# A change to a kernel

A Trainium2 kernel in raw Bass. Each change is traced through the code before it is run; then its result is given, and at the end why.

## The inputs

From the reference program:

~~~python
D_MODEL = 1024
BATCH = 1
SEQ = 256
DEPTH = 1
DEC_BATCH = 8
DEC_SEQ = 4
PAST_LEN = 1024
PAGE_SIZE = 128
M_HEADS = 4
M_DH = D_MODEL // 8
M_WIDTH = M_HEADS * M_DH
M_CHUNK = 64
A_HEADS = 8
A_KV = 2
A_HPG = A_HEADS // A_KV
A_DH = 64
A_WIDTH = A_HEADS * A_DH
CMP_STRIDE = 16
CMP_LEN = 2 * CMP_STRIDE
SEL_LEN = 64
N_SEL = 16
WINDOW = 512
Q_BLOCK = 128
SEL_Q_BLOCK = 64
ROPE_THETA = 500000.0
ROT_DIM = A_DH // 4
ATT_SCALE = A_DH ** -0.5
N_EXPERTS = 32
TOP_K = 4
D_EXPERT = D_MODEL
SWIGLU_LIMIT = 7.0
SWIGLU_ALPHA = 1.702
MOE_BLOCK = 128
EPS = 1e-6
IN_SIZES = (M_WIDTH, M_WIDTH, M_WIDTH, M_WIDTH, M_HEADS, M_HEADS, A_WIDTH, 6 * A_KV * A_DH, 3 * A_HEADS, D_MODEL, D_MODEL)
N_IN = 4 * M_WIDTH + 2 * M_HEADS + A_WIDTH + 6 * A_KV * A_DH + 3 * A_HEADS + 2 * D_MODEL
F_GATE_OFF = 4 * M_WIDTH + M_HEADS
kernel_name = 'hybrid_mlstm_nsa_moe_adaln_step'
~~~

The reference program's inputs, by name, type and shape:

~~~text
x_prompt: float32 [1, 256, 1024]
x_sample: float32 [8, 4, 1024]
cache_nsa_kv: float32 [1, 80, 128, 4, 2, 64]
state_win_kv: float32 [1, 8, 512, 2, 2, 64]
state_mlstm_C: float32 [1, 8, 4, 128, 128]
state_mlstm_n: float32 [1, 8, 4, 128]
state_mlstm_m: float32 [1, 8, 4]
page_table: int32 [8, 8]
c_prompt: float32 [1, 1024]
c_sample: float32 [8, 1024]
w_ada: float32 [1, 1024, 6144]
b_ada: float32 [1, 6144]
g_mix: float32 [1, 1024]
g_ffn: float32 [1, 1024]
w_in: float32 [1, 1024, 5408]
b_in: float32 [1, 5408]
q_norm_g: float32 [1, 64]
k_norm_g: float32 [1, 3, 64]
cmp_pe_k: float32 [1, 32, 64]
cmp_pe_v: float32 [1, 32, 64]
cmp_w_k: float32 [1, 32, 64, 64]
cmp_w_v: float32 [1, 32, 64, 64]
w_up_m: float32 [1, 512, 1024]
w_up_a: float32 [1, 512, 1024]
w_out: float32 [1, 1024, 1024]
w_router: float32 [1, 1024, 32]
b_router: float32 [1, 32]
w_gu: float32 [1, 32, 1024, 2048]
b_gu: float32 [1, 32, 2048]
w_dn: float32 [1, 32, 1024, 1024]
b_dn: float32 [1, 32, 1024]
~~~

## The kernel

This version passes the check below. Parts that the changes do not touch are left out, as marked.

~~~python
import numpy as np
import concourse.bass as bass
from concourse import mybir
from contextlib import ExitStack
F32 = mybir.dt.float32
BF16 = mybir.dt.bfloat16
I32 = mybir.dt.int32
U32 = mybir.dt.uint32
ALU = mybir.AluOpType
ACT = mybir.ActivationFunctionType
AX = mybir.AxisListType
P = 128
D = 1024
SEQ = 256
DB, DT = 8, 4
NTOK = SEQ + DB * DT
TILES = [(0, 128), (128, 128), (256, 32)]
# ... lines 18 to 25 left out
NEXP, TOPK = 32, 4
CAP = 64
OVER = (NTOK * TOPK + NEXP * (CAP - 1)) // CAP - NEXP
# ... lines 29 to 40 left out
def constants():
# ... lines 42 to 52 left out
    ang[:NTOK] = pos[:, None] * inv[None, :]
# ... lines 54 to 76 left out
    combo, j, tt = i // 32, (i % 32) // DT, i % DT
# ... lines 78 to 96 left out
    t["slot"] = np.tile(np.concatenate([np.arange(1, CAP + 1)] * 2), (P, 1))
# ... lines 98 to 110 left out
        self.eng, self.own, self.sem, self.count = eng, own, sem, {}
# ... lines 112 to 116 left out
def program(nc, a, outs):
# ... lines 118 to 122 left out
    with ctx:
# ... lines 124 to 126 left out
        def sem(name):
            if name not in names:
                names[name] = ctx.enter_context(nc.semaphore(name))
            return names[name]
        mod_dram = nc.dram_tensor("mod_rows", [1 + DB * DT, 6 * D], F32).ap()
# ... lines 132 to 157 left out
        hT = take(8, NTOK)
        qT = take(HPG, NTOK)
        qrT = take(HPG, NTOK)
        kselT = take(NTOK)
        kwinT = take(NTOK)
        oT = take(4, NTOK)
        hmT = take(MH, NTOK)
# ... lines 165 to 168 left out
        mq = take(8, NTOK)
# ... lines 170 to 192 left out
        def barrier(eng, who):
            n = barriers[who] = barriers.get(who, 0) + 1
            eng.drain().then_inc(sem("stage_left"), 1)
            eng.wait_ge(sem("stage_left"), 5 * n)
# ... lines 197 to 207 left out
        def chunk_of(tag):
            kind, n = tag[0:2]
            if kind == "ada":
                rows = slice(tag[2] * 512, tag[2] * 512 + 512)
# ... lines 212 to 222 left out
        chunk_at = {c[0]: n for n, c in enumerate(chunks)}
# ... lines 224 to 240 left out
        gi, gf, gb, ga_, gM, gnd, gml = (take(NTOK) for _ in range(7))
        gtmp = take(NTOK)
# ... lines 243 to 245 left out
        moT = take(MH, NTOK)
# ... lines 247 to 303 left out
        gffn = arena[:, mq.offset + 4 * NTOK:mq.offset + 4 * NTOK + D]
        at[0] = ARENA - 16 * NTOK
        gT = take(16, NTOK)
        mod = arena[:, gT.offset:gT.offset + 4 * D]
        KEPT = ARENA - 16 * NTOK - 348
# ... lines 309 to 315 left out
        assert at[0] <= ARENA - 16 * NTOK, at[0]
# ... lines 317 to 363 left out
        def bc(v, n):
            return v.partition_broadcast(n)
# ... lines 366 to 369 left out
        small = [(rows85[0:8, :], cols_of(0, 8)), (rows85[8:12, :], cols_of(1536, 4)),
# ... lines 371 to 376 left out
                 (gffn[0:9, :], bc(A["g_ffn"][0], 9)),
                 (mod[0:9, :], bc(A["b_ada"][0][2 * D:], 9))]
        row_bias = [(rowbias[:, 0:512], bc(b_in[1024:1536], P)), (rowbias[:, 512:ZN], bc(b_in[2048:3360], P))]
        further = [(C[:, NEAR:], A["tables"][:, NEAR:])]
        for kind, name in enumerate(("cmp_w_k", "cmp_w_v")):
# ... lines 382 to 391 left out
        merged = gT[:, 0:8, :]
        at[0] = BASE
        squares = take(D)
        h2 = take(3, D)
        scale2 = take(2, D)
        shift2 = take(2, D)
# ... lines 398 to 403 stand in the diff
        at[0] = w2.offset
        gate1 = take(2, D)
        assert at[0] <= BASE
        at[0] = 5 * WORDS
        bparts = take(3, D, dt=BF16)
        assert at[0] <= oT.offset
        mixed = arena[:, 38400 - 512:38400]
        assert h2T.offset + 8 * NTOK <= 38400 - 512
# ... lines 412 to 437 left out
        at[0] = gT.offset + 8 * NTOK
# ... lines 439 to 447 left out
        xT = take(8, CAP)
        gbuf = take(512)
        sgb = take(512)
        ub = take(512)
        assert at[0] <= h2.offset, at[0]
        at[0] = after_small
        actT = take(4, 2 * CAP)
        yb = take(512)
        oh = take(3, CAP)
        goh = take(3, 2 * CAP)
        GT = take(NTOK)
        bsel_gu = take(CAP, dt=BF16)
        bsel_dn = take(CAP, dt=BF16)
        ohb = take(3, CAP, dt=BF16)
# ... lines 462 to 464 left out
        assert at[0] <= gT.offset + 8 * NTOK
# ... lines 466 to 469 left out
        rests = [squares, arena[:, gbuf.offset:gbuf.offset + D], x[:, 2, :]]
        sample_mid = ub.bitcast(BF16)
        cb = arena[:, scale2.offset:scale2.offset + D].rearrange("p (a b) -> p a b", a=2)
        fin = arena[:, scale2.offset:scale2.offset + 3 * D].rearrange("p (a b) -> p a b", a=3)
        ROUNDS_OVER = -(-NTOK // CAP) - 1
        def ebank(k):
            return (bank_v + bank_s)[k]
        block = ctx.enter_context(nc.Block())
        def pe_late(pe, mm, tr, col_chunk, used):
            w = weights(pe, ("up_a", 0))
            for m in range(8):
                b = fill(pe, "v", ("up_a", m))
                for t in range(4):
                    last = mm(b[:, 0:NTOK], w[:, t, m * P:(m + 1) * P], oT[:, t, :], t == 0, t == 3)
# ... lines 484 to 498 left out
            def turn_rows(k, half):
# ... lines 500 to 503 left out
                for j in range(4):
                    last = tr(b[:, j * n:(j + 1) * n], h2[0:n, i, (4 * half + j) * P:(4 * half + j + 1) * P])
# ... lines 506 to 547 left out
            def beside(bank, half):
                return ebank(bank)[half * CAP:(half + 1) * CAP, :]
            def first_gather():
                pe.wait_ge(sem("spread_ready"), 1)
                for i, (o, n) in enumerate(TILES):
# ... lines 553 to 555 left out
            def gather(count):
                pe.wait_ge(sem("spread_ready"), count)
                pe.wait_ge(sem("parts_ready"), 3)
                for i, parts in enumerate((first_parts, second_parts)):
# ... lines 560 to 565 left out
            def turn(bank, rows, per):
                for j in range(4):
                    c = j // per * per * P + j % per
                    last = tr(ebank(bank)[:, j * P:(j + 1) * P], rows[:, c:c + (P - 1) * per + 1:per])
                return last
            def combine(bank, i):
                o, n = TILES[i]
                if i == 2:
                    for p0, half, c0 in SAMPLE_QUARTERS:
                        hp = slice(half * CAP, (half + 1) * CAP)
                        last = mm(ebank(bank)[p0:p0 + 32, 0:256], GT[hp, o:o + n], yb[hp, c0:c0 + 256], True, True)
                    return last
                for half in range(2):
                    hp = slice(half * CAP, (half + 1) * CAP)
                    last = mm(ebank(bank + half)[0:n, :], GT[hp, o:o + n], yb[hp, :], True, True)
                return last
            def pe_block(e):
# ... lines 583 to 600 left out
                pe.wait_ge(sem("y_drained"), e + 1)
# ... lines 602 to 605 left out
                pe.wait_ge(sem("spread_turned"), e + 1)
                pe.wait_ge(sem("sum_drained"), 3 * e + 1)
                pe.sem_inc(sem("sum_seen"), 1)
                combine(2, 2).then_inc(sem("sum_filled"), 1)
                pe.wait_ge(sem("act_ready"), e + 1)
                turn(6, ub, 4).then_inc(sem("act_turning"), 1)
                pe.wait_ge(sem("rows_copied"), e + 2)
# ... lines 613 to 618 stand in the diff
                        for half in range(2):
                            last = mm(beside(4, half), actT[:, j, c * CAP:(c + 1) * CAP], w[:, j, half * 512:half * 512 + 512],
                                      False, c == 1 and j == 3)
                        if c == 0 and j % 2:
                            i = j // 2
# ... lines 624 to 633 stand in the diff
            for i, (o, n) in enumerate(TILES):
                last = mm(b[:, 0:NEXP], K("ones", n), picked[0:n, i, :], i == 0, i == 2)
# ... lines 636 to 645 stand in the diff
                between(done)
                turn(r, 1)
                between(done)
                compress(r, 0)
                compress(r, 1)
                norm(r)
# ... lines 652 to 671 left out
                    between(r)
                    between(r)
        def blocks(eng, body, first=0):
            with eng.Fori(first, NEXP) as e:
                body(e)
            n = eng.value_load(over_n[0:1, 0:1], min_val=0, max_val=OVER)
# ... lines 678 to 683 stand in the diff
                v(ve.memset(t_.rearrange("p a b -> p (a b)"), 0.0))
            for m in range(8):
                b = got(("up_a", m))
                tt(gT[:, 8 + m, :], b[:, 0:NTOK], gT[:, 8 + m, :], mul, VD)
                tt(merged[:, m, :], gT[:, m, :], gT[:, 8 + m, :], add, "merged_ready")
            def bias_part(k):
# ... lines 690 to 695 left out
            def residual(i, half):
                o, n = TILES[i]
                hs = slice(half * 512, half * 512 + 512)
                b = got(("mix", half, i))
                if i < 2:
                    tt(mixed[0:n, :], b[0:n, :], gate1[0:n, 0, hs], mul, VD)
# ... lines 702 to 705 left out
                tt(x[0:n, i, hs], x[0:n, i, hs], mixed[0:n, :], add, "x_mixed")
                tt(h2[0:n, i, hs], x[0:n, i, hs], scale2[0:n, i // 2, hs], mul)
            def rows2(k):
# ... lines 709 to 712 left out
                for half in range(2):
                    hs = slice(half * 512, (half + 1) * 512)
                    stt(h2[0:n, i, hs], h2[0:n, i, hs], ss2[0:n, i:i + 1], shift2[0:n, i // 2, hs], mul, add, "h2_rows")
# ... lines 716 to 743 left out
            for p0, half, c0 in SAMPLE_QUARTERS:
                copy(xq[p0:p0 + 32, :], x[0:32, 2, half * 512 + c0:half * 512 + c0 + 256])
            for t_ in (yb, GT, ohx):
# ... lines 747 to 758 left out
            for i, (o, n) in enumerate(TILES):
                ts(ss2[0:n, i:i + 1], m8[0:n, i, 0:1], -1.0, mul, name="top_negated")
            placed(2)
            def spread_rows(dst, e):
                return ve.tensor_tensor(dst, K("slot", P, 0, CAP).unsqueeze(1).to_broadcast([P, 3, CAP]),
                                        slot_of_tok[:, :, bass.ds(e, 1)].to_broadcast([P, 3, CAP]), ALU.is_equal)
            def gated_rows(e):
                for i in range(3):
                    last = ve.scalar_tensor_tensor(out=goh[:, i, :], in0=K("slot"), scalar=slot_of_tok[:, i, bass.ds(e, 1)],
                                                   in1=gate_of_tok[:, i, bass.ds(e, 1)].to_broadcast([P, 2 * CAP]),
# ... lines 769 to 775 left out
            for name in ("gu_drained", "y_drained", "sum_drained"):
                ve.nop().then_inc(sem(name), 1)
            def select(dst, e):
                return ve.tensor_scalar(dst[0:96, :], ohx[0:96, bass.ds(e, 1)].to_broadcast([96, CAP]), 1.0, None, mul)
# ... lines 780 to 783 left out
            for i, (o, n) in enumerate(TILES):
                tt(EL[0:n, i, :], EL[0:n, i, :], picked[0:n, i, :], mul)
            red(ssa[:, 0:3], EL, add)
            for i, (o, n) in enumerate(TILES):
                recip(ssa[0:n, i:i + 1], ssa[0:n, i:i + 1])
                ts(G0[0:n, i, :], EL[0:n, i, :], ssa[0:n, i:i + 1], mul)
            v(gated_rows(0), "gated_ready")
            o3 = lambda t_: t_.rearrange("p (b e) -> p b e", b=OVER)
            full = [P, OVER, NEXP]
            def over_blocks():
                ts(ov, cnt, float(CAP), ALU.is_gt)
                for j in range(2, ROUNDS_OVER + 1):
                    ts(ovs, cnt, float(CAP * j), ALU.is_gt)
# ... lines 797 to 805 left out
            def over_experts():
# ... lines 807 to 813 left out
                ts(rnd64, rnd64, float(CAP), mul, float(CAP), add)
# ... lines 815 to 821 left out
            for i, (o, n) in enumerate(TILES):
# ... lines 823 to 825 left out
            for i, (o, n) in enumerate(TILES):
# ... lines 827 to 832 left out
            def ve_block(e):
                ve.wait_ge(sem("gate_filled"), e + 1)
                ve.tensor_scalar(gbuf, ebank(0)[:, :], 7.0, None, mn).then_inc(sem("g_ready"), 1)
# ... lines 836 to 839 left out
                ve.tensor_scalar(ub, ebank(1)[:, :], 7.0, -7.0, mn, mx).then_inc(sem("gu_drained"), 1)
                ve.wait_ge(sem("gu_product"), e + 1)
                ve.wait_ge(sem("gu_drained"), e + 2)
                ve.scalar_tensor_tensor(out=ub, in0=ub, scalar=1.0, in1=sgb, op0=add, op1=mul).then_inc(sem("act_ready"), 1)
# ... lines 844 to 846 left out
                for k, i in enumerate(ORDER):
                    o, n = TILES[i]
                    ve.wait_ge(sem("sum_filled"), 3 * e + k + 1)
                    if i == 2:
                        ve.tensor_tensor(cb[:, 0, 0:256], ebank(2)[:, 0:256], gate2q, mul).then_inc(sem("sum_drained"), 1)
                        ve.wait_ge(sem("sum_drained"), 3 * e + k + 2)
                        ve.tensor_tensor(xq, xq, cb[:, 0, 0:256], add).then_inc(sem("sum_added"), 1)
                        ve.wait_ge(sem("sum_added"), 3 * e + k + 1)
                        continue
                    for half in range(2):
                        ins = ve.tensor_tensor(cb[0:n, half, :], ebank(2 + half)[0:n, :], gate2[0:n, i // 2, half * 512:half * 512 + 512], mul)
                    ins.then_inc(sem("sum_drained"), 1)
                    ve.wait_ge(sem("sum_drained"), 3 * e + k + 2)
                    for half in range(2):
                        hs = slice(half * 512, half * 512 + 512)
                        ins = ve.tensor_tensor(x[0:n, i, hs], x[0:n, i, hs], cb[0:n, half, :], add)
                    ins.then_inc(sem("sum_added"), 1)
                    ve.wait_ge(sem("sum_added"), 3 * e + k + 1)
                ve.wait_ge(sem("dn_filled"), 2 * e + 1)
# ... lines 866 to 872 stand in the diff
            over_experts()
# ... lines 874 to 890 stand in the diff
            def rms2(k):
                i = ORDER[k]
                n = TILES[i][1]
                if k < 2:
                    se.wait_ge(sem("x_mixed"), k + 3)
                    act(squares[0:n, :], x[0:n, i, :], ACT.Square, accum_out=ss2[0:n, i:i + 1])
                    act(ss2[0:n, i:i + 1], ss2[0:n, i:i + 1], ACT.Sqrt, "rms", bias=K("eps", n), scale=1.0 / D)
                    return
                se.wait_ge(sem("x_mixed"), 2 * k + 1)
                act(squares[0:n, 0:512], x[0:n, i, 0:512], ACT.Square, accum_out=ssa[0:n, 3:4])
                act(ssa[0:n, 3:4], ssa[0:n, 3:4], ACT.Identity, bias=K("eps", n), scale=1.0 / D)
                se.wait_ge(sem("x_mixed"), 2 * k + 2)
                act(squares[0:n, 512:], x[0:n, i, 512:], ACT.Square, accum_out=ss2[0:n, i:i + 1])
                act(ss2[0:n, i:i + 1], ss2[0:n, i:i + 1], ACT.Sqrt, "rms", bias=ssa[0:n, 3:4], scale=1.0 / D)
            def rows2_turned(k):
                i = ORDER[k]
                o, n = TILES[i]
                for half in range(2):
                    b = got(("h2T", i, half))
                    act(h2T[:, 4 * half:4 * half + 4, o:o + n], b[:, 0:4 * n].rearrange("p (j n) -> p j n", j=4), ACT.Copy, SD)
# ... lines 911 to 916 left out
            se.nop().then_inc(sem("spread_turned"), 1)
            def rows_copy(count):
                se.wait_ge(sem("rows_filled"), count)
                se.activation(xr[:, :], ebank(5)[:, :], ACT.Copy).then_inc(sem("rows_copied"), 1)
            def rows_turned(count):
                se.wait_ge(sem("rows_turning"), count)
                se.activation(xT.rearrange("p (h j) s -> p j h s", h=2), ebank(7).rearrange("p (j h s) -> p j h s", j=4, h=2),
                              ACT.Copy).then_inc(sem("rows_turned"), 1)
            rows_copy(1)
            rows_turned(1)
            for i, (o, n) in enumerate(TILES):
# ... lines 928 to 930 left out
            for i, (o, n) in enumerate(TILES):
                hi = (first_parts[:, 0, :], second_parts[:, 0, :], sample_parts)[i]
                act(hi[0:n, :], h2[0:n, i, :], ACT.Copy, "high_parts")
            for i, (o, n) in enumerate(TILES):
                se.wait_ge(sem("rest_ready"), i + 1)
                if i == 2:
                    act(sample_mid[0:n, :], rests[i][0:n, :], ACT.Copy)
                mid = (first_parts[:, 1, :], second_parts[:, 1, :], sample_parts[32:64, :])[i]
                act(mid, rests[i][0:n, :], ACT.Copy, "middle_parts")
            def se_block(e):
                se.wait_ge(sem("g_ready"), e + 1)
                se.activation(sgb, gbuf, ACT.Sigmoid, scale=1.702).then_inc(sem("sigmoid_ready"), 1)
                rows_copy(e + 2)
# ... lines 944 to 955 stand in the diff
                dma(dst[0:DB * DT, 1, :], mod_dram[1:1 + DB * DT, part * D:(part + 1) * D], name)
                dma(dst[:, 0, :], bc(mod_dram[0, part * D:(part + 1) * D], P), name)
            mod_rows(gate1, 2, "gate1_rows")
            for i, (o, n) in enumerate(TILES):
                src = A["x_prompt"][0][o:o + n] if i < 2 else A["x_sample"].rearrange("b t d -> (b t) d")
                dma(x[0:n, i, :], src, "x_again")
            dma(brow[0:32, :], A["b_gu"][0][:, 0:D], "bias_loaded")
            dma(brow[32:64, :], A["b_gu"][0][:, D:2 * D], "bias_loaded")
            dma(brow[64:96, :], A["b_dn"][0], "bias_loaded")
            mod_rows(scale2, 4, "scale2_rows")
            mod_rows(shift2, 3, "scale2_rows")
            dma(wr, A["w_router"][0].rearrange("(t p) e -> p t e", p=P), "router_loaded")
            dma(brt, bc(A["b_router"][0], P), "router_loaded")
            pool.wait_ge(sem("bias_parts"), 1)
            for k in range(3):
                for j in range(3):
# ... lines 972 to 985 stand in the diff
            def load_chunk(k, e):
                if k < 4:
                    src = wg[bass.ds(e, 1), k * 256:(k + 1) * 256, :]
                else:
                    src = wd[bass.ds(e, 1), (k - 4) * 512:(k - 3) * 512, :]
                sp.dma_start(eslots[k], src.rearrange("o (p t) n -> p (o t n)", p=P)).then_inc(sem(f"expert_weights_{k}"), 16)
# ... lines 992 to 1003 left out
            def reload(e1, expert):
                for k in range(6):
                    if k < 4:
                        sp.wait_ge(sem("gu_filled"), 4 * e1 - 3 + k)
                    else:
                        sp.wait_ge(sem("dn_filled"), 2 * e1 + (k - 5))
                    load_chunk(k, expert)
            with sp.Fori(1, NEXP) as e:
                reload(e, e)
            sp.wait_ge(sem("over_known"), 1)
            n = sp.value_load(over_n[0:1, 0:1], min_val=0, max_val=OVER)
            with sp.If(n > 0):
# ... lines 1016 to 1031 stand in the diff
            sp.wait_ge(sem("output_stored"), 16 * 8)
            barrier(sp, "sp")
        @block.tensor
        def _(pe):
            def mm(out, l, r, first, last):
                return pe.matmul(out, l, r, start=first, stop=last)
            def tr(out, in_):
                n = in_.shape[0]
                return pe.transpose(out, in_, ident[0:n, 0:n])
# ... lines 1041 to 1045 left out
            for t in range(8):
                last = tr(b[:, t * 9:t * 9 + 9], crow[0:9, t * P:(t + 1) * P])
            filled("v", last)
            for i, (o, n) in enumerate(TILES):
                pe.wait_ge(sem("x_normed"), i + 1)
                for half in range(2):
                    b = fill(pe, "s", ("hT", i, half))
                    for j in range(4):
                        last = tr(b[:, j * n:(j + 1) * n], x[0:n, i, (4 * half + j) * P:(4 * half + j + 1) * P])
# ... lines 1055 to 1071 left out
            def ada_turn(part):
                after(pe, "v", ("ada", part))
                b = fill(pe, "v", ("adaT", part))
                for a_ in range(2):
                    last = tr(b[:, a_ * P:(a_ + 1) * P], quarters_of[:, part, a_ * P:(a_ + 1) * P])
# ... lines 1077 to 1081 left out
            filled("s", tr(b[:, 0:85], rows85[0:85, :]))
# ... lines 1083 to 1089 left out
            def row_chunk(c):
                w_ = ROW_CHUNKS[c][1]
                w = weights(pe, ("row", c))
                for i, (o, n) in enumerate(TILES):
                    b = fill(pe, "v", ("row", c, i))
                    for t in range(8):
# ... lines 1096 to 1099 left out
                        else:
                            for j, (c0, cw) in enumerate(quarters(w_)):
# ... lines 1102 to 1104 left out
            def col_group(c, m):
# ... lines 1106 to 1108 left out
                for t in range(8):
                    last = mm(b[:, 0:NTOK], cur["col"][:, t, m * P:(m + 1) * P], hT[:, t, :], t == 0, t == 7)
# ... lines 1111 to 1120 left out
            def turn_tile(i):
                o, n = TILES[i]
                pe.wait_ge(sem("q_rows"), i + 1)
                for name, src in (("q", qn), ("qr", qr)):
                    b = fill(pe, "s", (name, i))
                    for j in range(4):
                        last = tr(b[:, j * n:(j + 1) * n], src[0:n, i % 2, j * P:(j + 1) * P])
# ... lines 1128 to 1130 left out
                tr(b[:, 0:n], kvrows(i, n, 2))
                filled("s", tr(b[:, n:2 * n], kvrows(i, n, 4)))
            def prompt_out(i):
                pe.wait_ge(sem("cmp_probs"), i + 1)
                b = fill(pe, "s", ("pc", i))
                filled("s", tr(b[:, 0:P], sc_c[:, i, :]))
# ... lines 1137 to 1148 left out
            for name, c in (("gi", ZI), ("gf", ZF)):
                b = fill(pe, "v", name)
                for i, (o, n) in enumerate(TILES):
                    last = tr(b[0:4, o:o + n], ze(i, n, c, 4))
# ... lines 1153 to 1162 left out
            for kp in range(4):
                c = (kp % 2) * 512 + (kp // 2) * P
                last = tr(b[:, kp * P:(kp + 1) * P], pair[:, c:c + P])
# ... lines 1166 to 1178 left out
            filled("v", tr(b[:, 0:P], vc_heads.rearrange("p h n -> p (h n)")))
# ... lines 1180 to 1182 left out
            for i in range(2):
                for g in range(2):
                    b = fill(pe, "v", ("cs", i, g))
                    gp = slice(g * DH, (g + 1) * DH)
# ... lines 1187 to 1198 left out
            filled("v", tr(b[:, 0:32], n0r[0:32, :]))
# ... lines 1200 to 1202 left out
            for i, (o, n) in enumerate(TILES):
                tr(b[0:n, i * 4:i * 4 + 4], ga_[0:4, o:o + n])
                tr(b[0:n, 12 + i * 4:16 + i * 4], gnd[0:4, o:o + n])
            tr(b[0:32, 24:28], gws[0:4, :])
            tr(b[0:32, 28:32], gwi[0:4, :])
            filled("v", tr(b[0:8, 32:36], gwc[0:4, :]))
# ... lines 1209 to 1213 left out
            for h in range(MH):
                q_, k_ = mq[:, h, :], mq[:, 4 + h, :]
                b = fill(pe, "v", ("krow", h))
                for i, (o, n) in enumerate(TILES):
                    last = tr(b[0:n, o:o + P], k_[:, o:o + n])
                filled("v", last)
                b = fill(pe, "v", ("M", h))
                filled("v", mm(b[:, 0:NTOK], K("head_row", 4, h * P, (h + 1) * P), gM[0:4, :], True, True))
# ... lines 1222 to 1227 left out
                for half in range(2):
                    b = fill(pe, "s", ("CT", h, half))
                    for j in range(4):
                        bb = half * 4 + j
                        last = tr(b[:, j * P:(j + 1) * P], C0h[:, h % 2, bb * P:(bb + 1) * P])
# ... lines 1233 to 1237 left out
                v_ = [ze(i, n, ZV + h * MD, MD) for i, (o, n) in enumerate(TILES)]
# ... lines 1239 to 1277 left out
                for i, (o, n) in enumerate(TILES):
                    last = tr(b[:, o:o + n], hrw[0:n, h % 2, o:o + P])
                filled("v", last)
                gate_groups(HEAD_GATES[h][4])
            def scores(u):
# ... lines 1283 to 1286 left out
                gp = slice(g * DH, (g + 1) * DH)
# ... lines 1288 to 1291 left out
            def turned(u):
# ... lines 1293 to 1296 left out
                for m in range(2 * nt):
                    last = tr(b[:, m * P:(m + 1) * P], Su[:, u % 2, m * P:(m + 1) * P])
# ... lines 1299 to 1319 left out
            barrier(pe, "pe")
# ... lines 1321 to 1338 left out
            def keys(r, quads):
                tv = rows_of(r)
                for q4 in quads:
                    b = fill(pe, "s", ("ks", r, q4))
                    for q in range(4):
                        m, par = (4 * q4 + q) // 2, q % 2
                        last = tr(b[:, q * P:(q + 1) * P], tv[m][:, par, 2 * P:3 * P])
# ... lines 1346 to 1352 left out
            def window(r):
                pe.wait_ge(sem(f"win_rows_{r % 2}"), 32 * (r // 2 + 1))
                for q2 in range(2):
                    b = fill(pe, "s", ("kw", r, q2))
                    for q in range(4):
                        last = tr(b[:, q * P:(q + 1) * P], wns[r % 2][:, q2, q, 0:P])
# ... lines 1359 to 1366 left out
            def rows(r):
                pe.wait_ge(sem("vc_shifted"), r + 1)
                b = fill(pe, "v", ("vc_rows", r))
                for b2 in range(2):
                    last = tr(b[0:NC_S, b2 * P:(b2 + 1) * P], vc2[:, b2, 0:NC_S])
                filled("v", last)
            def four(tag, width, lhs, rhs):
                b = fill(pe, "v", tag)
                for c in range(4):
                    b2, g = c // 2, c % 2
                    gp = slice(g * DH, (g + 1) * DH)
# ... lines 1378 to 1380 left out
            def up(r, count):
                if r < 3:
                    return
                for _ in range(count):
# ... lines 1385 to 1388 left out
                    for t in range(4):
                        last = mm(b[:, 0:NTOK], cur["up"][:, t, m * P:(m + 1) * P], hmT[:, t, :], t == 0, t == 3)
# ... lines 1391 to 1401 left out
            def pick(r):
# ... lines 1403 to 1406 left out
                filled("s", tr(b[0:NC_S, 0:P], pnrm[:, 0:NC_S]))
# ... lines 1408 to 1412 left out
            def recent(r):
# ... lines 1414 to 1421 left out
                for t in range(4):
                    last = tr(b[:, t * P:(t + 1) * P], Sw[:, t * P:(t + 1) * P])
                filled("s", last)
                b = fill(pe, "s", ("PTv", r))
                filled("s", tr(b[0:32, 0:P], Sw[:, 512:544]))
# ... lines 1427 to 1438 left out
            def select(r):
                tv = rows_of(r)
                for half in range(2):
                    pe.wait_ge(sem("sel_probs"), 2 * r + half + 1)
                    b = fill(pe, "s", ("PTs", r, half))
                    for t in range(4):
                        last = tr(b[:, t * P:(t + 1) * P], Ss[:, (half * 4 + t) * P:(half * 4 + t + 1) * P])
                    filled("s", last)
                b = fill(pe, "s", ("PTn", r))
                filled("s", tr(b[0:32, 0:P], Ss[:, 1024:1056]))
# ... lines 1449 to 1467 left out
            for r in range(4):
                last = tr(b[0:DH, r * P:(r + 1) * P], orow[:, r, :])
            filled("v", last)
            pe.wait_ge(sem("prompt_out"), 1)
            for i in range(2):
                b = fill(pe, "s", ("oT", i))
                for t in range(4):
                    last = tr(b[:, t * P:(t + 1) * P], ob[:, i, t * P:(t + 1) * P])
                filled("s", last)
            barrier(pe, "pe")
            pe_late(pe, mm, tr, col_chunk, used)
        def store_state(eng, dma, h):
            eng.wait_ge(sem("new_state"), h + 1)
            dma(C_prompt[0][0, h], Cpr[:, h % 2, :], f"state_stored_{h % 2}")
            dma(C_sample[0][:, h].rearrange("b v k -> v b k"), C0h[:, h % 2, :].rearrange("p (b k) -> p b k", b=DB), f"state_stored_{h % 2}")
        @block.vector
        def _(ve):
# ... lines 1485 to 1487 left out
            def tt(out, p, q, op, name=None):
                v(ve.tensor_tensor(out, p, q, op), name)
# ... lines 1490 to 1513 left out
            for i, (o, n) in enumerate(TILES):
# ... lines 1515 to 1517 left out
            def ada_part(part):
                b = got(("ada", part))
                for j in range(4):
                    cs = slice((part - 2) * D + j * 256, (part - 2) * D + (j + 1) * 256)
                    tt(mod[0:9, cs], b[32 * j:32 * j + 9, 0:256], mod[0:9, cs], add, VD if j == 3 else None)
            def row_chunk(c):
                _, w_, zc = ROW_CHUNKS[c]
                for i, (o, n) in enumerate(TILES):
# ... lines 1526 to 1530 left out
                    for j, (c0, cw) in enumerate(parts):
# ... lines 1532 to 1549 left out
            for half in range(2):
                hs = slice(4 * half, 4 * half + 4)
                for t in (4 * half, 4 * half + 2):
                    ts(hT[:, t, 0:SEQ], hT[:, t, 0:SEQ], smod[:, 0, t, 0:1], mul, smod[:, 1, t, 0:1], add)
                hs_ = hT[:, hs, SEQ:NTOK].rearrange("p t (b d) -> p t b d", d=DT)
                tt(hs_, hs_, smod[:, 0, hs, 1:9].unsqueeze(3).to_broadcast([P, 4, DB, DT]), mul)
                tt(hs_, hs_, smod[:, 1, hs, 1:9].unsqueeze(3).to_broadcast([P, 4, DB, DT]), add, "h_even")
# ... lines 1557 to 1621 left out
            copy(gi[0:4, :], b[0:4, 0:NTOK], VD)
            b = got("gf")
            copy(gf[0:4, :], b[0:4, 0:NTOK], VD)
# ... lines 1625 to 1709 left out
            for i, (o, n) in enumerate(TILES):
# ... lines 1711 to 1717 left out
            for h in range(MH):
# ... lines 1719 to 1731 left out
                for i, (nc_, dc, n) in enumerate(((0, 128, P), (129, 257, P), (258, 386, 32))):
# ... lines 1733 to 1748 left out
                hs = hrw[0:32, hb, 256:384]
                stt(hs, b[0:32, 0:128], wiT[0:32, h:h + 1], hs, mul, add, VD)
# ... lines 1751 to 1755 left out
                ts(hs, hs, d_, mul)
# ... lines 1757 to 1780 left out
                tt(hmT[:, h, :], b[:, 0:NTOK], moT[:, h, :], mul, VD)
            def masked(u):
                br, i, g, jp = UNITS[u]
                nk, ub = (i + 1) * P, u % 2
                b = got(("sc", u))
                m0 = CC["causal"][1] - nk
                s3 = Su[:, ub, 0:2 * nk].rearrange("p (h n) -> p h n", h=2)
# ... lines 1788 to 1810 left out
            barrier(ve, "ve")
# ... lines 1812 to 1824 left out
            def compress(r, kind):
# ... lines 1826 to 1833 left out
                for g in range(2):
                    gb_ = slice(g * P, (g + 1) * P)
# ... lines 1836 to 1879 left out
            def spans(r):
# ... lines 1881 to 1889 left out
                for half in range(2):
                    for m in range(2):
                        cs = slice(m * 256, (m + 1) * 256)
# ... lines 1893 to 1896 left out
            def up(r, count):
                if r == 3:
                    for _ in range(count):
                        m = next(up_steps)
                        b = got(("up_m", m))
                        tt(gT[:, m, :], b[:, 0:NTOK], gT[:, m, :], mul, VD)
# ... lines 1903 to 1930 left out
            barrier(ve, "ve")
            ve_late(ve, v, got, copy, tt, ts, stt, red, recip)
        @block.scalar
        def _(se):
            s = Steps(se, "scalar_step", sem)
            def act(out, in_, f, name=None, **kw):
                s(se.activation(out, in_, f, **kw), name)
# ... lines 1938 to 1943 left out
            for i, (o, n) in enumerate(TILES):
                act(sqs[0:n, :], x[0:n, i, :], ACT.Square, accum_out=ssum[0:n, i:i + 1])
                act(ssum[0:n, i:i + 1], ssum[0:n, i:i + 1], ACT.Sqrt, "rms", bias=K("eps", n), scale=1.0 / D)
            for i, (o, n) in enumerate(TILES):
                for half in range(2):
                    b = got(("hT", i, half))
                    act(hT[:, 4 * half:4 * half + 4, o:o + n], b[:, 0:4 * n].rearrange("p (j n) -> p j n", j=4), ACT.Copy, SD)
            b = got("cols")
            act(mix_cols.rearrange("p a b -> p (a b)"), b[:, 61:85], ACT.Copy, "cols_ready")
            act(colT[:, 0:61], b[:, 0:61], ACT.Copy, SD)
            act(colT[:, 4:8], colT[:, 4:8], ACT.Copy, scale=MD ** -0.5)
            se.wait_ge(sem("prompt_cleared"), 1)
            act(cTp[:, :, 2, 0:16], colT[:, 29:61].rearrange("p (k l) -> p k l", k=2), ACT.Copy)
# ... lines 1957 to 1960 left out
            def col_group(c, m):
                b = got(("col", c, m))
                k = c * 4 + m
                act(mq[:, k, :], b[:, 0:NTOK], ACT.Identity, SD, bias=colT[:, k:k + 1], scale=MD ** -0.5 if c else 1.0)
            groups = iter(GATE_GROUPS)
            def gate_groups(count):
                for _ in range(count):
# ... lines 1968 to 1971 left out
                    act(dst, b[:, 0:NTOK], ACT.Sigmoid, SD, bias=colT[:, k:k + 1])
# ... lines 1973 to 1975 left out
            def turned_tile(i):
                o, n = TILES[i]
                for name, dst in (("q", qT), ("qr", qrT)):
                    b = got((name, i))
                    act(dst[:, :, o:o + n], b[:, 0:4 * n].rearrange("p (j n) -> p j n", j=4), ACT.Copy, SD)
                b = got(("k", i))
                act(kselT[:, o:o + n], b[:, 0:n], ACT.Copy)
                act(kwinT[:, o:o + n], b[:, n:2 * n], ACT.Copy, SD)
            def prompt_probs(i):
                b = got(("pc", i))
                act(ptc[:, i, :], b[:, 0:P], ACT.Copy, SD)
# ... lines 1987 to 2000 left out
            for i, (o, n) in enumerate(TILES):
# ... lines 2002 to 2004 left out
            for kind in range(2):
                for g in range(2):
                    for par in range(2):
                        c = (2 * kind + par) * P
                        act(cTp[par * DH:(par + 1) * DH, kind, g, :], b[g * DH:(g + 1) * DH, c:c + P], ACT.Copy,
# ... lines 2010 to 2029 left out
            for h in range(MH):
# ... lines 2031 to 2036 left out
                for half in range(2):
                    b = got(("CT", h, half))
                    act(CTh[:, hb, half * 512:(half + 1) * 512], b[:, :], ACT.Copy, SD)
                gate_groups(sum(HEAD_GATES[h][1:]))
            assert next(groups, None) is None
            def exps(u):
                br, i, g, jp = UNITS[u]
                nk, ub, us = (i + 1) * P, u % 2, u % 4
                se.wait_ge(sem("score_max"), u + 1)
                for hh in range(2):
                    act(Su[:, ub, hh * nk:(hh + 1) * nk], Su[:, ub, hh * nk:(hh + 1) * nk], ACT.Exp, "probs",
                        bias=stat[:, us, 8 + hh:9 + hh], scale=SCALE, accum_out=stat[:, us, 12 + hh:13 + hh])
            turned_steps, exp_steps = iter(range(len(UNITS) + 2)), iter(range(len(UNITS) + 2))
            def unit_turned():
                u = next(turned_steps, len(UNITS) + 2) - 1
                if 0 <= u < len(UNITS):
                    w = 2 * (UNITS[u][1] + 1) * P
                    b = got(("pt", u))
                    act(PTu[:, u % 2, 0:w], b[:, 0:w], ACT.Copy, SD)
# ... lines 2056 to 2059 left out
            barrier(se, "se")
            def turn(r, part):
                for m2 in (2 * part, 2 * part + 1):
                    b = got(("cT", r, 1, m2))
                    for g in range(2):
                        act(cTs[1][:, g, :, m2 * 32:(m2 + 1) * 32], b[:, g * 256:(g + 1) * 256].rearrange("p (s u) -> p u s", u=8),
                            ACT.Copy, SD if g else None)
# ... lines 2067 to 2072 left out
            def keys(r, quads):
                for q4 in quads:
                    b = got(("ks", r, q4))
                    act(ksT[:, q4 // 2, (q4 % 2) * 512:(q4 % 2) * 512 + 512], b[:, :], ACT.Copy, SD)
# ... lines 2077 to 2079 left out
            def window(r):
                for q2 in range(2):
                    b = got(("kw", r, q2))
                    act(kwT[:, q2, :], b[:, :], ACT.Copy, SD)
# ... lines 2084 to 2096 left out
            def pick(r):
                b = got(("PTc", r))
                act(PTc[0:NC_S, :], b[0:NC_S, 0:P], ACT.Copy, SD)
            def recent(r):
                b = got(("PTw", r))
                act(PTw[:, 0:4, :], b[:, :].rearrange("p (t n) -> p t n", t=4), ACT.Copy, SD)
                b = got(("PTv", r))
                act(PTw[0:32, 4, :], b[0:32, 0:P], ACT.Copy, SD)
                for half, hi in ((0, 512), (1, 1056)):
                    cs = slice(512 * half, hi)
                    after(se, "v", ("sc_s", r, half))
                    act(Ss[:, cs], Ss[:, cs], ACT.Exp, "sel_probs", bias=st4[:, 1:2], scale=SCALE, accum_out=st4[:, 5 + 2 * half:6 + 2 * half])
            def select(r):
                for half in range(2):
                    b = got(("PTs", r, half))
                    act(PTs[:, 4 * half:4 * half + 4, :], b[:, :].rearrange("p (t n) -> p t n", t=4), ACT.Copy, SD)
                b = got(("PTn", r))
                act(PTs[0:32, 8, :], b[0:32, 0:P], ACT.Copy, SD)
# ... lines 2115 to 2118 left out
            for i in range(2):
                b = got(("oT", i))
                act(oT[:, :, i * P:(i + 1) * P], b[:, :].rearrange("p (t n) -> p t n", t=4), ACT.Copy, SD)
            barrier(se, "se")
            se_late(se, act, got)
        @block.gpsimd
        def _(pool):
            def dma(out, in_, name, tiny=False):
                pool.dma_start(out, in_, allow_slow_non_contiguous=tiny).then_inc(sem(name), 16)
# ... lines 2128 to 2133 left out
            def window_rows(r):
                for b2 in range(2):
                    dma(wns[r % 2][:, b2, :, :], A["state_win_kv"][0][2 * r + b2].rearrange("(c p) a g d -> p c (a g d)", p=P),
# ... lines 2137 to 2191 left out
            barrier(pool, "pool")
            pool_late(pool, dma)
        @block.sync
        def _(sp):
# ... lines 2196 to 2240 left out
            barrier(sp, "sp")
# ... lines 2242 to 2248 left out
            barrier(sp, "sp")
# ... lines 2250 to 2270 left out
~~~

## The check

Each version is built for the chip and then run in the instruction-level simulator with its race detector on. The run must end, and the outputs must be finite and agree with the reference within bounds. A version can fail by a data race, a semaphore race, a deadlock, NaN or inf, wrong values, a read of memory that it has not written, or a refusal by the build. The simulator fills memory that was never written with NaN and refuses most reads of bytes that still belong to an earlier tile.

## Change 1, to the kernel above

~~~diff
--- before.py
+++ after.py
@@ -398,6 +398,7 @@
         h2T = take(8, NTOK)
         assert at[0] <= 38400
         gate2 = arena[:, h2T.offset:h2T.offset + 2 * D].rearrange("p (a b) -> p a b", a=2)
+        gate2y = gate2[:, 1, 0:512]
         gate2q, xq = (arena[:, shift2.offset + D + n * 256:shift2.offset + D + (n + 1) * 256] for n in range(2))
         SAMPLE_QUARTERS = [(32 * c, c // 2, (c % 2) * 256) for c in range(4)]
         brow = arena[:, h2T.offset:h2T.offset + D]
@@ -613,6 +614,11 @@
                 turn(7, xr, 2).then_inc(sem("rows_turning"), 1)
                 pe.wait_ge(sem("act_turned"), e + 1)
                 for c in range(2):
+                    if c == 1:
+                        pe.wait_ge(sem("gated_ready"), e + 1)
+                        for i, (o, n) in enumerate(TILES):
+                            last = tr(ebank(6)[:, o:o + n], goh[0:n, i, :])
+                        last.then_inc(sem("spread_turning"), 1)
                     pe.wait_ge(sem(f"expert_weights_{4 + c}"), 16 * e + 16)
                     w = W[4 + c].rearrange("p (t n) -> p t n", t=4)
                     for j in range(4):
@@ -624,10 +630,6 @@
                             pe.wait_ge(sem("sum_drained"), 3 * e + i + 2)
                             combine(2, i).then_inc(sem("sum_filled"), 1)
                     last.then_inc(sem("dn_filled"), 1)
-                pe.wait_ge(sem("gated_ready"), e + 1)
-                for i, (o, n) in enumerate(TILES):
-                    last = tr(ebank(6)[:, o:o + n], goh[0:n, i, :])
-                last.then_inc(sem("spread_turning"), 1)
             pe.wait_ge(sem("bias_placed"), 16 * 9)
             first_gather()
             b = fill(pe, "v", "count")
@@ -636,10 +638,19 @@
             filled("v", last)
             pe.wait_ge(sem("rows_copied"), 1)
             turn(7, xr, 2).then_inc(sem("rows_turning"), 1)
-            blocks(pe, pe_block)
-            barrier(pe, "pe")
-            for i in range(3):
-                combine(2 * i, i).then_inc(sem("tail_filled"), 1)
+            done = blocks(pe, pe_block)
+            pe.wait_ge(sem("spread_turned"), done + 1)
+            pe.wait_ge(sem("sum_drained"), 3 * done + 1)
+            pe.sem_inc(sem("sum_seen"), 1)
+            pe.wait_ge(sem("y_gated"), 1)
+            for i in range(2):
+                o, n = TILES[i]
+                for half in range(2):
+                    hp = slice(half * CAP, (half + 1) * CAP)
+                    mm(ebank(2 * i + half)[0:n, :], GT[hp, o:o + n], ub[hp, :], True, True).then_inc(sem("tail_filled"), 1)
+            pe.wait_ge(sem("y_drained"), done + 1)
+            pe.sem_inc(sem("sum_seen"), 1)
+            combine(5, 2).then_inc(sem("tail_filled"), 1)
             barrier(pe, "pe")
         def rounds(turn, near, compress, norm, rows, score, pick, spans, recent, recent_out, select, between):
             def front(r, done):
@@ -678,6 +689,7 @@
             with eng.If(n > 0):
                 with eng.Fori(NEXP, NEXP + n) as e:
                     body(e)
+            return NEXP + n
         def ve_late(ve, v, got, copy, tt, ts, stt, red, recip):
             VD, add, mul, sub, mx, mn = "v_drained", ALU.add, ALU.mult, ALU.subtract, ALU.max, ALU.min
             for t_ in (EL, slot_of_tok, gate_of_tok):
@@ -866,7 +878,7 @@
                 select(bsel_dn, e + 1).then_inc(sem("dn_bias_ready"), 1)
                 ve.wait_ge(sem("spread_turning"), e + 1)
                 gated_rows(e + 1).then_inc(sem("gated_ready"), 1)
-            ve.wait_ge(sem("gate2_rows"), 16 * 5)
+            ve.wait_ge(sem("gate2_rows"), 16 * 7)
             ve_block(0)
             over_blocks()
             ve_block(1)
@@ -874,17 +886,16 @@
             for i in range(3):
                 ve_block(2 + i)
                 over_rows(i)
-            blocks(ve, ve_block, 5)
-            barrier(ve, "ve")
-            for i, (o, n) in enumerate(TILES[0:2]):
-                ve.wait_ge(sem("tail_filled"), i + 1)
-                for half in range(2):
-                    hs = slice(half * 512, half * 512 + 512)
-                    tt(fin[0:n, i, hs], ebank(2 * i + half)[0:n, :], gate2[0:n, 0, hs], mul, "y_gated")
-            tt(fin[:, 1, 512:], fin[:, 1, 512:], x[:, 1, 512:], add, "y_rows_late")
-            ve.wait_ge(sem("tail_filled"), 3)
-            tt(fin[:, 2, 0:256], ebank(4)[:, 0:256], gate2q, mul)
-            tt(fin[:, 2, 0:256], fin[:, 2, 0:256], xq, add, "y_rows_late")
+            done = blocks(ve, ve_block, 5)
+            ve.wait_ge(sem("dn_filled"), 2 * done)
+            ve.tensor_tensor(ub, ebank(4)[:, :], gate2y, mul).then_inc(sem("y_gated"), 1)
+            for i, half in ((0, 1), (1, 0), (1, 1)):
+                hs = slice(half * 512, half * 512 + 512)
+                ve.wait_ge(sem("tail_filled"), 2 * i + half + 1)
+                tt(fin[:, i, hs], ebank(2 * i + half)[:, :], x[:, i, hs], add, "y_rows")
+            ve.wait_ge(sem("tail_filled"), 5)
+            tt(fin[:, 2, 0:256], ebank(5)[:, 0:256], gate2q, mul)
+            tt(fin[:, 2, 0:256], fin[:, 2, 0:256], xq, add, "y_rows")
             barrier(ve, "ve")
         def se_late(se, act, got):
             SD = "s_drained"
@@ -944,12 +955,13 @@
                 se.wait_ge(sem("act_turning"), e + 1)
                 se.activation(actT.rearrange("p j s -> p (j s)"), ebank(6)[:, :], ACT.Copy).then_inc(sem("act_turned"), 1)
                 rows_turned(e + 2)
+                se.wait_ge(sem("spread_turning"), e + 1)
+                se.activation(GT[:, :], ebank(6)[:, 0:NTOK], ACT.Copy).then_inc(sem("spread_turned"), 1)
                 se.wait_ge(sem("dn_filled"), 2 * e + 2)
                 se.activation(yb[:, :], ebank(4)[:, :], ACT.Copy).then_inc(sem("y_drained"), 1)
-                se.wait_ge(sem("spread_turning"), e + 1)
-                se.activation(GT[:, :], ebank(6)[:, 0:NTOK], ACT.Copy).then_inc(sem("spread_turned"), 1)
             blocks(se, se_block)
-            barrier(se, "se")
+            se.wait_ge(sem("tail_filled"), 1)
+            act(squares[:, 0:512], ebank(0)[:, :], ACT.Copy, "first_rows")
             barrier(se, "se")
         def pool_late(pool, dma):
             def mod_rows(dst, part, name):
@@ -972,14 +984,14 @@
                     dma(bias3[32 * k:32 * k + 32, j * D:(j + 1) * D], bparts[32 * j:32 * j + 32, k, :], "bias_placed")
             pool.wait_ge(sem("v_filled"), tags["v"].index(("router", 1)) + 1)
             dma(gate2[:, 0, :], bc(mod_dram[0, 5 * D:6 * D], P), "gate2_rows")
+            for half in range(2):
+                c = 5 * D + half * 512
+                dma(gate2y[half * CAP:(half + 1) * CAP, :], bc(mod_dram[0, c:c + 512], CAP), "gate2_rows")
             for p0, half, c0 in SAMPLE_QUARTERS:
                 c = 5 * D + half * 512 + c0
                 dma(gate2q[p0:p0 + 32, :], mod_dram[1:1 + DB * DT, c:c + 256], "gate2_rows")
-            barrier(pool, "pool")
-            for i, half in ((0, 0), (0, 1), (1, 0)):
-                hs = slice(half * 512, half * 512 + 512)
-                pool.wait_ge(sem("y_gated"), 2 * i + half + 1)
-                pool.tensor_tensor(fin[:, i, hs], fin[:, i, hs], x[:, i, hs], ALU.add).then_inc(sem("y_rows"), 1)
+            pool.wait_ge(sem("first_rows"), 1)
+            pool.tensor_tensor(fin[:, 0, 0:512], squares[:, 0:512], x[:, 0, 0:512], ALU.add).then_inc(sem("y_rows_first"), 1)
             barrier(pool, "pool")
         def sp_late(sp):
             wg, wd = A["w_gu"][0], A["w_dn"][0]
@@ -1016,16 +1028,15 @@
                 with sp.Fori(0, n) as b:
                     expert = sp.value_load(over_e[0:1, bass.ds(b, 1)], min_val=0, max_val=NEXP - 1)
                     reload(NEXP + b, expert)
-            barrier(sp, "sp")
-            for i, half in ((0, 0), (0, 1), (1, 0), (1, 1)):
+            for k, (i, half) in enumerate(((0, 1), (0, 0), (1, 0), (1, 1))):
                 o, n = TILES[i]
                 hs = slice(half * 512, half * 512 + 512)
-                if (i, half) == (1, 1):
-                    sp.wait_ge(sem("y_rows_late"), 1)
+                if (i, half) == (0, 0):
+                    sp.wait_ge(sem("y_rows_first"), 1)
                 else:
-                    sp.wait_ge(sem("y_rows"), 2 * i + half + 1)
+                    sp.wait_ge(sem("y_rows"), 2 * i + half)
                 sp.dma_start(y_prompt[0][o:o + n, hs], fin[0:n, i, hs]).then_inc(sem("output_stored"), 16)
-            sp.wait_ge(sem("y_rows_late"), 2)
+            sp.wait_ge(sem("y_rows"), 4)
             for p0, half, c0 in SAMPLE_QUARTERS:
                 c = half * 512 + c0
                 sp.dma_start(y_sample.rearrange("b t d -> (b t) d")[:, c:c + 256], fin[p0:p0 + 32, 2, 0:256]).then_inc(sem("output_stored"), 16)
~~~

### Trace

1. Hunks in order.
 - `gate2y = gate2[:, 1, 0:512]`: a view inside the h2T region.
 - `pe_block`: the three transposes of `goh` into `ebank(6)`, with their `gated_ready` wait and `spread_turning` increment, move from the block's end to between c=0 and c=1.
 - PE tail: barrier removed. Four matmuls of `GT` by `ub` go into banks 0 to 3, then `combine(5, 2)`; `tail_filled` reaches 5.
 - `blocks` returns `NEXP + n`.
 - VE: `gate2_rows` wait becomes 16*7; the tail computes `ub = ebank(4) * gate2y`, then adds x to banks 1, 2, 3, then handles bank 5.
 - SE: the `GT` copy comes before the `yb` copy; the tail copies `ebank(0)` to `squares`.
 - Pool: two `gate2y` DMAs, and one add into `fin[:, 0, 0:512]`.
 - SP: barrier removed, new store order and waits.

2. `gate2y`. The h2T region holds 8*288 = 2304 words and `gate2` needs 2048. `gate2y` is words 1024 to 1535 of it. The visible readers of `gate2` index `i // 2` with i < 2, so row 1 had no visible reader. The DMAs follow the `("router", 1)` wait, as the old `gate2[:, 0, :]` DMA does. Rows 0-63 get gate columns 0-511 and rows 64-127 get columns 512-1023. There are 1+2+4 = 7 DMAs, matching `16 * 7`. Closed.

3. Does the earlier transpose overwrite something live in bank 6? The last user is `turn(6, ub, 4)`, copied out by SE under `act_turned`. PE has `pe.wait_ge(sem("act_turned"), e + 1)` before the c loop. The next block's `turn(6, ...)` follows `spread_turned >= (e+1)+1`. The bank 4 accumulation is interleaved with bank 6 only, so its has_written bits stay. Closed.

4. Is `GT` overwritten while a combine still reads it? In block e, `combine(2, 2)` and `combine(2, 0..1)` (c=0, j=1 and j=3) read the previous `GT`. The transposes are issued after them at c=1. The Trainium skill's TensorE page says matmuls complete in program order, so `spread_turning` e+1 implies that those reads ended. For `yb`, SE waits for `dn_filled` 2e+2, which is later still. Closed.

5. Does a cycle appear? Block 0: `gated_ready` is 1 from `v(gated_rows(0), "gated_ready")`; PE passes and increments `spread_turning` to 1. VE waits for 1, then makes `gated_ready` 2. Block 1 needs 2. Middle block 10 needs 11, given at the end of VE block 9. SE copies `GT` on 1, so `spread_turned` is 2 for block 1. In the last block, e = done-1, PE needs `gated_ready` done, given at the end of VE block done-2. SE no longer waits for c=1 before `GT`, which only frees it earlier. No cycle. With `spread_turned` now before `y_drained`, a reader of `yb` needs its own wait: `pe.wait_ge(sem("y_drained"), e + 1)` stands before `combine(2, 2)`.

6. PE tail counts with n = 0, done = 32: `spread_turned` ends at 1+32 = 33 = done+1; `sum_drained` at 1+96 = 97 = 3*done+1; `y_drained` at 33. With n = 5, done = 37: 38, 112, 38. All match. The values are built like `3 * e + 1` in the loop. `sum_seen` gains two increments, and no printed line waits on it. A waiter among the lines left out cannot be judged.

7. Are banks 0 to 3 and 5 free when the tail writes them? Banks 0 and 1 were read by VE for `gbuf` and `ub` before `ve.wait_ge(sem("gu_drained"), e + 2)` and `act_ready`, on which PE waited. Banks 2 and 3 are covered by `sum_drained` 3*done+1. Bank 5 was last read by `rows_copy(e + 2)`, and PE waited for `rows_copied` e+2. Closed.

8. Tail arithmetic. For prompt rows the gate is one vector, so GT-transposed times (y*gate) equals (GT-transposed times y)*gate. The sample still uses `yb` and `gate2q`. `ub` was last read by `turn(6, ub, 4)`, before `dn_filled` 2*done. VE writes `ub`, PE waits for `y_gated` 1. Closed.

9. Who else touches bank 4 at that moment? VE: `ve.wait_ge(sem("dn_filled"), 2 * done)` and then `ve.tensor_tensor(ub, ebank(4)[:, :], gate2y, mul)`. SE, in its last block with e = done-1: `se.wait_ge(sem("dn_filled"), 2 * e + 2)`, which is 2*done, and then `se.activation(yb[:, :], ebank(4)[:, :], ACT.Copy)`. Both engines are released by the same increment, 64 with n = 0, and both read the whole bank over all 128 partitions. Is either ordered behind the other? VE waits for no `y_drained` before its read; SE does not wait for `y_gated`. PE's `y_drained` wait comes later and orders only `combine(5, 2)`. Nothing separates the two reads. The Trainium skill's PSUM page says that any two engines on one bank and quadrant at once raise PSUM_COLLISION, ScalarE read with VectorE read included, and that colliding reads mostly return wrong data. The old tail had one engine, SE, reading bank 4, with a barrier after it. This suspicion does not close.

10. Tail consumers. `tail_filled`: PE reaches 1 (bank 0), 2, 3, 4, then 5 (combine). SE waits for 1 and reads bank 0. VE waits for 2, 3, 4 for banks 1, 2, 3 (`2 * i + half + 1`), then 5 for bank 5. These banks are separate between the engines. `fin[:, 0, 0:512]` covers `cb`; Pool writes it after `first_rows`, which follows `tail_filled` 1, then `y_gated`, then VE's last `sum_added` wait. The x rows that Pool reads are ordered the same way. Pool's operands are all in SBUF: `squares`, `x`, `fin`. Legal.

11. Does `squares[:, 0:512]` overlap `ub`, which PE may still read for tile 1? The start of the `xT`, `gbuf`, `sgb`, `ub` run is in lines left out; only `assert at[0] <= h2.offset` is printed. This stays undecided and is no finding.

12. Stores. `y_rows` increments: (0,1) gives 1, (1,0) gives 2, (1,1) gives 3, sample gives 4. SP waits for 1, `y_rows_first` 1, then 2, 3, 4. Eight DMAs give `16 * 8`. Each engine loses exactly one barrier and keeps one, so `5 * n` still balances. Closed.

13. Weighing. Counts, addresses and values agree in the printed lines, and no deadlock appears. The one fault is the unordered pair on bank 4, released together by `dn_filled` 2*done on every schedule. Both accesses are reads, so it counts only if the checker treats a bank conflict between two readers as one; the chip does. The forecast is a PSUM bank conflict between VE's `ub` product and SE's `yb` copy, with a pass the alternative if the detector ignores pairs of reads.

Verdict before the run: it fails with a data race (chance of passing: 47 in 100).

### Result

The version failed with a data race.

~~~text
PsumBankConflict: PSUM bank conflict (core 0): DVE READ(bank_s0) and the earlier Activation READ(bank_s0) both use PSUM bank 4, partitions 0-31, and nothing orders them: the earlier instruction is Activation instruction #485 and engine DVE is only synchronized with Activation instructions through #482.
Prior Instruction I-6535 : ACT Activation wait:S[dn_filled]>=R[Activation_tmp_6532] out=[dt.float32@arena_set+45692:[[47396, 128], [1, 512]]] in=[dt.float32@bank_s0_set:[[512, 128], [1, 512]], 0, 1, 0] func=ActivationFunctionType.Copy  update:S[y_drained]++1
Current Instruction I-5687 : DVE TensorTensor wait:S[dn_filled]>=R[DVE_tmp_5684] out=[dt.float32@arena_set+26624:[[47396, 128], [1, 512]]] in=[dt.float32@bank_s0_set:[[512, 128], [1, 512]], dt.float32@arena_set+36576:[[47396, 128], [1, 512]]] op=AluOpType.mult  update:S[y_gated]++1
~~~

## Trying a fix

Step 9 found this: I-5687 is VE's `gate2y` product and I-6535 is SE's `yb` copy, both reading `bank_s0` behind `dn_filled`. VE must wait for SE's last `y_drained` before reading; its count is one starting nop plus `done` copies, hence `done + 1`.

~~~diff
--- before.py
+++ after.py
@@ -889,4 +889,5 @@
             done = blocks(ve, ve_block, 5)
             ve.wait_ge(sem("dn_filled"), 2 * done)
+            ve.wait_ge(sem("y_drained"), done + 1)
             ve.tensor_tensor(ub, ebank(4)[:, :], gate2y, mul).then_inc(sem("y_gated"), 1)
             for i, half in ((0, 1), (1, 0), (1, 1)):
~~~

The last copy's increment now precedes VE's read of bank 4. SE's copy needs only `dn_filled`, so no cycle forms, and PE already uses the same count. Taking the takes as contiguous, the message's offsets put `ub` at 26624 to 27135 and `squares` from 27360, easing step 11. The remaining risk is a fault hidden in the tail behind this point, perhaps another user of `squares` in lines left out. A pass is likely. Chance of passing: 84 in 100.

The patched version passed the check.

The pass confirms that ordering SE's last copy before VE's read of bank 4 removes the reported conflict; the patched version was not run on a chip. "VE must wait" is too strict: the rule asks only that the two reads be ordered, in either order. The patch cures the fault; its kept `dn_filled` wait is now implied. "SE's copy needs only `dn_filled`" is too narrow: SE's queue first passes `spread_turning` too. No cycle follows, since no printed SE wait before the copy needs `y_gated`.

## Why change 1 failed

The deciding rule is the PSUM page's: two engines on one bank and quadrant need ordering, reads against reads included. The detector enforces the same.

In the passing kernel's tail, SE's last copy was followed by a barrier, and VE read that bank only after it, behind `tail_filled`. The page measured such pairs of reads raising PSUM_COLLISION and returning mostly wrong data, so on a chip the outputs can be wrong. This kernel was not run on one.

The trace in hindsight. The forecast was right, and step 9 decided it. Three statements are false. Step 9: "The old tail had one engine, SE, reading bank 4"; the old VE tail also read `ebank(4)[:, 0:256]`, after the barrier and `tail_filled` 3. Step 3: "interleaved with bank 6 only"; during c = 0 `combine(2, i)` also writes banks 2 and 3; the conclusion holds, since those are other banks than 4. Step 10: "`fin[:, 0, 0:512]` covers `cb`"; both start at `scale2.offset`, but `cb` is 1024 words long, so that slice covers only `cb[:, 0, :]`; the ordering found there still holds.

The result settles step 13's doubt: the detector does report two readers. Steps 6 and 11 left `sum_seen` waiters and the `squares`/`ub` placement open; the patched version keeps both and passes in the simulator, which shows no fault there but nothing about the chip.

To carry over. When a change drops a barrier or lets another engine access a PSUM bank, list every engine that touches that bank and check that any two accesses by different engines to the same 32-partition quadrant of it are ordered, even if all of them are reads.
